# A change to a kernel

A Trainium2 kernel in raw Bass. Each change is traced through the code before it is run; then its result is given, and at the end why.

## The inputs

From the reference program:

~~~python
D_MODEL = 1024
BATCH = 1
SEQ = 512
DEPTH = 1
CHUNK = 64
Q_BLOCK = 128
N_MEM = 256
EPS = 1e-6
SB_HD = 128
SB_HEADS = D_MODEL // SB_HD
SB_W = SB_HEADS * SB_HD
ML_HEADS = 4
ML_HD = D_MODEL // ML_HEADS
ML_W = ML_HEADS * ML_HD
X_HEADS = 4
X_HD = D_MODEL // X_HEADS
X_W = X_HEADS * X_HD
CONV_W = 4
D_FF = 4 * D_MODEL
N_BRANCH = 3
IN_SIZES = (SB_W, SB_W, SB_W, ML_W, ML_W, ML_W, ML_W, ML_HEADS, ML_HEADS, X_W, N_BRANCH * D_MODEL)
IN_SPLITS = tuple(int(v) for v in np.cumsum(IN_SIZES)[:-1])
N_IN = int(sum(IN_SIZES))
GRID_W = 64
CTX_LEN = 256
N_BRANCH_2 = 4
MIX_WIDTH = D_MODEL // N_BRANCH_2
POOL_WINDOWS = (2, 4, 8, 16)
POOL_GROUPS = len(POOL_WINDOWS)
FNET_GROUPS = 4
HYENA_ORDER = 2
HYENA_BANDS = 16
HYENA_POS_DIM = 1 + 2 * HYENA_BANDS
HYENA_FILTER_HIDDEN = 64
HYENA_DECAY_TARGET = 1e-2
HYENA_FAST_DECAY = 0.3
HYENA_SLOW_DECAY = 1.5
HYENA_DECAY_SHIFT = 0.05
SHORT_CONV = 3
NA_HEAD_DIM = 64
NA_HEADS = MIX_WIDTH // NA_HEAD_DIM
NA_WIN_H = 8
def setup_inputs(seed=0):
    out = dict(first_inputs(seed))
    for name, value in second_inputs(seed + 1).items():
        if name != "x":
            out[name + "_2"] = value
    return out
def setup_inputs(seed=0):
    import zlib
    import numpy as np
    out = dict(_drawn_inputs(seed))
    spreads = {}
    factors = {'g_mix': 4.226,
     'b_gate': 8.0,
     'conv_b': 64.0,
     'ml_norm_g': 8.0,
     'g_mem': 8.0,
     'q_norm_g': 8.0,
     'k_norm_g': 8.0,
     'g_mlp': 3.335,
     'ctx_2': 6.533,
     'c_ctx_2': 3.08,
     'b_mod_2': 8.0,
     'norm1_g_2': 8.0,
     'norm2_g_2': 40.668,
     'pool_scale_2': 59.437,
     'hyena_conv_b_2': 29.659,
     'hyena_filt_w1_2': 6.187,
     'hyena_filt_b1_2': 8.0,
     'hyena_filt_w2_2': 5.972,
     'hyena_filt_b2_2': 8.0,
     'hyena_filt_w3_2': 5.218,
     'hyena_filt_b3_2': 39.774,
     'hyena_freq_2': 8.0,
     'na_rpb_2': 200.0,
     'ffn_conv_b_2': 200.0,
     'final_norm_g_2': 25.722}
    for name, (base, spread) in spreads.items():
        noise = np.random.default_rng([zlib.crc32(name.encode()), seed]).standard_normal(out[name].shape)
        drawn = base * np.exp(spread * noise) if base else spread * noise
        out[name] = jnp.asarray(drawn.astype(out[name].dtype))
    for name, factor in factors.items():
        out[name] = (out[name] * factor).astype(out[name].dtype)
    return out
~~~

## The kernel

This version passes the check below. Parts that the changes do not touch are left out, as marked.

~~~python
from contextlib import ExitStack
import numpy as np
import concourse.bass as bass
from concourse import mybir
F32 = mybir.dt.float32
F32R = mybir.dt.float32r
ALU = mybir.AluOpType
ACT = mybir.ActivationFunctionType
AX = mybir.AxisListType.X
P = 128
D = 1024
KT = D // P
S = 512
TT = S // P
M = 256
MT = M // P
EPS = 1e-6
SB_HEADS, SB_HD = 8, 128
ML_HEADS, ML_HD = 4, 256
X_HEADS, X_HD = 4, 256
FF_TILES = 4 * D // P
MIX = 256
GATES2 = 4
NA_HEADS, NA_HD = 4, 64
GRID = 64
# ... lines 26 to 30 left out
SLOTS = 4
# ... lines 32 to 37 left out
COL_AT, NCOLS = {}, 0
# ... lines 39 to 47 left out
class Counter:
    def __init__(self, sem, step=1):
        self.sem, self.step, self.n = sem, step, 0
# ... lines 51 to 72 left out
        self.prog, self.n, self.chunks = prog, n, chunks
        self.bodies, self.per, self.base, self.marks, self.heads = {}, {}, {}, {}, {}
class Engine:
    def __init__(self, prog, sem):
        self.prog, self.steps, self.counter = prog, [], Counter(sem)
    def do(self, emit, *waits, counter=None):
# ... lines 79 to 81 left out
        for w in waits:
# ... lines 83 to 86 left out
        if loop:
            waits = [w for w in waits if isinstance(w, Last) or w.loop is loop]
        def step(e, j):
            newest = {}
            for w in waits:
                back = 0
                if isinstance(w, Last):
                    if w.pending:
                        if w.name not in w.pending.marks:
                            continue
                        back, w = 1, w.pending.marks[w.name]
                    elif w.event is None:
                        continue
                    else:
                        w = w.event
                value, at = w.value(j, loop, back), w.reached(loop, back)
                if w.counter not in newest or at > newest[w.counter][0]:
                    newest[w.counter] = at, value
            for c, (_, value) in newest.items():
                if not isinstance(value, int) or value > 0:
                    e.wait_ge(c.sem, value)
            emit(e, j).then_inc(counter.sem, counter.step)
# ... lines 109 to 113 left out
class Program:
    def __init__(self):
        self.loop, self.marks, self.chunk = None, {}, 0
# ... lines 117 to 124 left out
    def mark(self, name, event):
        (self.loop.marks if self.loop else self.marks)[name] = event
        return event
    def last(self, name):
        if self.loop is None:
            return Last(self.marks.get(name))
        if name in self.loop.marks:
            return Last(self.loop.marks[name])
        return Last(self.marks.get(name), pending=self.loop, name=name)
    def loop_of(self, n, chunks, describe):
        if n == 0:
            return
        loop = self.loop = Loop(self, n, chunks)
        first = self.chunk
        describe()
        assert self.chunk == first + chunks and chunks % SLOTS == 0
        self.chunk = first + chunks * n
        self.loop = None
        for counter, per in loop.per.items():
            counter.n = loop.base[counter] + per * n
        self.marks.update(loop.marks)
        for engine, body in loop.bodies.items():
            def run(e, _, body=body, engine=engine):
                heads = {}
                for w in loop.heads.get(engine, []):
                    heads[w.counter] = max(heads.get(w.counter, 0), w.value(0, None))
                for c, value in heads.items():
                    if value > 0:
                        e.wait_ge(c.sem, value)
                if n == 1:
                    for s in body:
                        s(e, 0)
                else:
                    with e.Fori(0, n) as j:
                        for s in body:
                            s(e, j)
            engine.steps.append(run)
class Machine:
    def __init__(self, nc, total_chunks, stream):
        self.nc, self.prog, self.total, self.stream, self.loaded = nc, Program(), total_chunks, stream, 0
        sem = nc.alloc_semaphore
        self.pe, self.act, self.dve = (Engine(self.prog, sem(n)) for n in ("pe_done", "act_done", "dve_done"))
# ... lines 167 to 174 left out
        self.bank = [nc.alloc_psum_tensor(f"bank{b}", [P, 512], F32) for b in range(8)]
    def place(self, name, kib, shape, dtype=F32):
        return self.nc.alloc_sbuf_tensor_at(name, shape, dtype, offset=self.base + int(kib * 1024))
# ... lines 178 to 185 left out
    def take(self, matmuls, *waits, later=None):
# ... lines 187 to 193 left out
        return self.pe.do(lambda e, j: matmuls(e, j, self.whi[slot], self.wlo[slot]),
                          self.chunk_event(self.lo_split, c), *waits, counter=self.used)
# ... lines 196 to 231 left out
    def fetch(self, name, dst, src, *waits):
        self.load_chunks(self.prog.chunk + SLOTS)
        return self.sp.do(lambda e, j: e.dma_start(dst, src), *waits, counter=Counter(self.nc.alloc_semaphore(name), 16))
    def bank_free(self, b):
        return self.prog.last(f"bank{b} free")
    def free_bank(self, b, event):
        self.prog.mark(f"bank{b} free", event)
    def product_tile(self, b, hi, lo, *waits, cols=S, later=None):
        def mm(e, j, whi, wlo):
            out = self.bank[b][:, 0:cols]
            for k in range(KT):
                w = slice(k * P, (k + 1) * P)
                e.matmul(out, whi[:, w], hi[:, k, 0:cols], start=(k == 0), stop=False)
                e.matmul(out, whi[:, w], lo[:, k, 0:cols], start=False, stop=False)
                i = e.matmul(out, wlo[:, w], hi[:, k, 0:cols], start=False, stop=(k == KT - 1))
            return i
        return self.take(mm, self.bank_free(b), *waits, later=later)
    def before_group(self):
        self.split_high(self.prog.chunk + LEAD)
    def product_group(self, hi, lo, ready, cols=S):
        c, slots = self.prog.chunk, [(self.prog.chunk + i) % SLOTS for i in range(4)]
        self.prog.chunk += 4
        waits = [Event(self.lo_split, c + i + 1) for i in range(4)] + [self.bank_free(b) for b in slots]
        def mm(k, slot):
            def one(e, j):
                out, w = self.bank[slot][:, 0:cols], slice(k * P, (k + 1) * P)
                e.matmul(out, self.whi[slot][:, w], hi[:, k, 0:cols], start=(k == 0), stop=False)
                e.matmul(out, self.whi[slot][:, w], lo[:, k, 0:cols], start=False, stop=False)
                return e.matmul(out, self.wlo[slot][:, w], hi[:, k, 0:cols], start=False, stop=(k == KT - 1))
            return one
        for k in range(KT - 1):
            for slot in slots:
                self.pe.do(mm(k, slot), ready[k], *waits)
                waits = []
        used = [(slot, self.pe.do(mm(KT - 1, slot), ready[KT - 1], counter=self.used)) for slot in slots]
        for i in range(4, 4 + LEAD):
            if c + i < self.total:
                self.split_high(c + i)
        return used
    def product_rows(self, banks, hi, lo, k0, nk, width, total_k, *waits, later=None):
        def mm(e, j, whi, wlo):
            for t, b in enumerate(banks):
                tok = slice(t * P, (t + 1) * P)
                out = self.bank[b][:, 0:width]
                for n in range(nk):
                    k, w = k0 + n, slice(n * width, (n + 1) * width)
                    e.matmul(out, hi[:, k, tok], whi[:, w], start=(k == 0), stop=False)
                    e.matmul(out, lo[:, k, tok], whi[:, w], start=False, stop=False)
                    i = e.matmul(out, hi[:, k, tok], wlo[:, w], start=False, stop=(k == total_k - 1))
            return i
        if k0 == 0:
            waits = (*waits, *(self.bank_free(b) for b in banks))
        return self.take(mm, *waits, later=later)
    def split(self, hi, lo, src, *waits):
        a = self.act.do(lambda e, j: e.activation(hi(j), src(j), ACT.Copy), *waits)
        return self.dve.do(lambda e, j: e.tensor_tensor(lo(j), src(j), hi(j).bitcast(F32), ALU.subtract), a)
def program(nc, t):
# ... lines 289 to 291 left out
    prog, last, mark, place, bank = m.prog, m.prog.last, m.prog.mark, m.place, m.bank
    consts = place("consts", 48, [P, len(CONSTS), P])
    cols = place("cols", 53.5, [P, NCOLS])
    small = place("small", 55, [P, 256])
    C = {n: consts[:, i, :] for i, n in enumerate(CONSTS)}
    ident, ones = C["ident"], C["ones"]
    epsc = small[:, 255:256]
    def col(name, i=0):
        return cols[:, COL_AT[name] + i:COL_AT[name] + i + 1]
    hhi, hlo = place("hhi", 56, [P, KT, S], F32R), place("hlo", 72, [P, KT, S], F32R)
# ... lines 302 to 306 left out
    mod_row_sb, mod_row_x = place("mod_row_sb", 183.25, [P, 256]), place("mod_row_x", 203, [P, 256])
    mod = place("mod", 206.625, [P, 48, 2])
# ... lines 309 to 313 left out
    eps_set = dve.do(lambda e, j: e.memset(epsc, EPS))
    class Norm:
        def __init__(self, name, src, n, at, bufs=2, sums=7):
            self.name, self.src, self.n, self.bank, self.squared = name, src, n, sums, []
            self.sq = [place(f"{name}_sq{i}", at + i * n / 256, [P, n]) for i in range(bufs)]
            self.r = place(f"{name}_r", at + bufs * n / 256, [P, n])
        def square(self, k, *ready):
            q = self.sq[k % len(self.sq)]
            self.squared.append((k, act.do(lambda e, j: e.activation(q[:], self.src[:, k, 0:self.n], ACT.Square),
                                           *ready, last(f"{self.name} sq{k % len(self.sq)} read"))))
        def add(self):
            k, a = self.squared.pop(0)
            q = self.sq[k % len(self.sq)]
            self.sum = pe.do(lambda e, j: e.matmul(bank[self.bank][:, 0:self.n], ones, q[:], start=(k == 0), stop=(k == KT - 1)),
                             a, got_consts, m.bank_free(self.bank))
            mark(f"{self.name} sq{k % len(self.sq)} read", self.sum)
        def root(self):
            n, r = self.n, self.r
            a = act.do(lambda e, j: e.activation(r[:], bank[self.bank][:, 0:n], ACT.Sqrt, bias=epsc, scale=1.0 / D), self.sum, eps_set)
            m.free_bank(self.bank, a)
# ... lines 334 to 351 stand in the diff
    x = dve.do(lambda e, j: e.tensor_tensor(cact, csg, cin, ALU.mult), a)
    a = act.do(lambda e, j: e.activation(crhs[:, :, 0:2], cact, ACT.Copy), x)
    c_ready = dve.do(lambda e, j: e.tensor_tensor(crhs[:, :, 2:4], cact, crhs[:, :, 0:2].bitcast(F32), ALU.subtract), a)
    def mod_pair(b, row, at, *waits, later=None):
        for c in range(2):
            def mm(e, j, whi, wlo, c=c):
                for n in range(4):
                    k, w = 4 * c + n, slice(n * 256, (n + 1) * 256)
                    e.matmul(bank[b][0:4, 0:256], crhs[:, k, :], whi[:, w], start=(k == 0), stop=False, skip_group_check=True)
                    i = e.matmul(bank[b][0:2, 0:256], crhs[:, k, 0:2], wlo[:, w], start=False, stop=(k == KT - 1), skip_group_check=True)
                return i
            used = m.take(mm, c_ready, *([m.bank_free(b)] if c == 0 else []), later=later)
        made = []
        def copy():
            made.append(dve.do(lambda e, j: e.tensor_copy(row[0:4, :], bank[b][0:4, 0:256]), used, last("mod row read"), *waits))
        def turn():
            def both(e, j):
                for i in range(2):
                    ins = e.matmul(bank[b][:, 256 + 4 * i:260 + 4 * i], row[:, i * P:(i + 1) * P], ident[:, 0:4], start=True, stop=True)
                return ins
            made.append(mark("mod row read", pe.do(both, made[0], got_consts)))
        def add():
            m.free_bank(b, dve.do(lambda e, j: e.tensor_reduce(mod[:, bass.ds(at(j), 2), :], bank[b][:, 256:264].rearrange("p (t s w) -> p t w s", t=2, s=2),
                                                               AX, ALU.add), made[1]))
        return copy, turn, add
    def run_all(steps):
        for step in steps:
            step()
        steps.clear()
    def raw_tile(b, dst, *waits, on_act=None):
        w = m.product_tile(b, hhi, hlo, h_ready, later=on_act)
        store = lambda: m.free_bank(b, act.do(lambda e, j: e.activation(dst(j), bank[b][:], ACT.Copy), w, *waits))
        if on_act is None:
            store()
        else:
            on_act.append(store)
    def dve_now():
        return Event(dve.counter, dve.counter.n)
    def act_now():
        return Event(act.counter, act.counter.n)
    def pe_now():
        return Event(pe.counter, pe.counter.n)
    def used_now():
        return Event(m.used, m.used.n)
    norm = Norm("norm_mix", x0, S, 136)
# ... lines 397 to 401 left out
    h_tiles = norm.tiles(hhi, hlo, lambda k: col("g_mix", k), None)
# ... lines 403 to 411 left out
    def tiles_to(dst, scale, hi, lo, base=0, cols_=S, count=SLOTS):
# ... lines 413 to 419 left out
        for k0 in range(0, KT, nk):
            w = m.product_rows(list(range(toks)), hi, lo, k0, nk, width, KT, h_ready)
        for tt in range(toks):
            m.free_bank(tt, store(tt, bank[tt][:, 0:width], w))
    for u, (b, w) in enumerate(m.product_group(hhi, hlo, h_tiles)):
        m.free_bank(b, act.do(lambda e, j, u=u, b=b: e.activation(q[:, u, :], bank[b][:], ACT.Copy, scale=SB_HD ** -0.5), w, h_ready))
# ... lines 426 to 438 left out
    def sb_head():
        ks = dve.do(lambda e, j: e.tensor_copy(kst[:], k_[:, j, :]), sb_in, last("sb kst read"))
# ... lines 441 to 444 left out
        on_act = []
# ... lines 446 to 471 left out
        copy, turn, add = mod_pair(2, mod_row_sb, lambda j: j * 2, later=on_act)
# ... lines 473 to 484 left out
    def stored_gates(first, raw, bhi, blo, bias, sig=sig, prod=prod):
        y_ready, raw_in = dve_now(), act_now()
        def body():
            for u in range(SLOTS):
                b, half = prog.chunk % 4, u % 2
# ... lines 490 to 492 left out
                if first:
                    x = dve.do(lambda e, j, b=b, u=u, half=half: e.tensor_tensor(resid[:, j * SLOTS + u, :], bank[b][:], sig[half][:], ALU.mult), w, g)
                    m.free_bank(b, x)
                else:
                    x = dve.do(lambda e, j, b=b, half=half: e.tensor_tensor(prod[:], bank[b][:], sig[half][:], ALU.mult), w, g, last("prod read"))
                    m.free_bank(b, x)
                    mark("prod read", dve.do(lambda e, j, u=u: e.tensor_tensor(resid[:, j * SLOTS + u, :], resid[:, j * SLOTS + u, :], prod[:], ALU.add), x))
                mark(f"sig{half} read", x)
        prog.loop_of(2, SLOTS, body)
    def colj(name, i):
        return cols[:, bass.ds(i + COL_AT[name], 1)]
    stored_gates(True, resid, yhi, ylo, lambda i: colj("b_gate", i))
    sb_done = used_now()
    mqk = place("ml_qk", 104, [P, 2 * KT, S])
    mq, mk = mqk[:, 0:KT, :], mqk[:, KT:2 * KT, :]
    hm = place("ml_hm", 120, [P, ML_HEADS, TT, ML_HD])
    mv = place("ml_v", 136, [P, TT, ML_HEADS, ML_HD + 1])
    wgt = place("ml_w", 152.25, [P, 1280])
    pmat = place("ml_p", 157.25, [P, 1280])
    kst2 = place("ml_kst", 162.25, [P, 2, S])
# ... lines 513 to 519 stand in the diff
    mgate = place("ml_gate", 174.5, [P, KT, S])
    hst = place("ml_hst", 152.25, [P, TT, ML_HD])
    rows = [place(f"ml_row{i}", 156.25 + 2 * i, [P, S]) for i in range(2)]
    ml_sig = [place(f"ml_sig{i}", 162.25 + 2 * i, [P, S]) for i in range(2)], place("ml_prod", 166.25, [P, S])
    mhi, mlo = place("ml_yhi", 104, [P, KT, S], F32R), place("ml_ylo", 136, [P, KT, S], F32R)
    for i in range(2):
        zero = dve.do(lambda e, j, i=i: e.memset(pad[i][:, 0:3], 0.0), sb_done)
    onescol = dve.do(lambda e, j: e.memset(mv[:, :, :, ML_HD:ML_HD + 1], 1.0), sb_done)
    bi = prog.chunk % 4
    wi = m.product_tile(bi, hhi, hlo, h_ready)
    bf = prog.chunk % 4
    wf = m.product_tile(bf, hhi, hlo, h_ready)
    f1 = act.do(lambda e, j: e.activation(r_f[:], bank[bf][:], ACT.Identity, bias=col("b_f")), wf, sb_done)
    i1 = act.do(lambda e, j: e.activation(r_i[:], bank[bi][:], ACT.Identity, bias=col("b_i")), wi, sb_done)
# ... lines 534 to 536 left out
    a = act.do(lambda e, j: e.activation(r_t[:], r_t[:], ACT.Exp, scale=-1.0), a)
    a = act.do(lambda e, j: e.activation(r_t[:], r_t[:], ACT.Ln, bias=1.0), a)
    x = dve.do(lambda e, j: e.scalar_tensor_tensor(r_f[:], r_f[:], 0.0, r_t[:], ALU.min, ALU.subtract), a)
    x1 = dve.do(lambda e, j: e.memset(r_a[:], 1.0), sb_done)
    x = dve.do(lambda e, j: e.tensor_tensor_scan(r_t[:], r_a[:], r_f[:], 0.0, ALU.mult, ALU.add), x, x1)
    x = dve.do(lambda e, j: e.tensor_tensor(r_i[:], r_i[:], r_t[:], ALU.subtract), x)
    x = dve.do(lambda e, j: e.tensor_tensor_scan(r_f[:], r_a[:], r_i[:], 0.0, ALU.mult, ALU.max), x)
    x = dve.do(lambda e, j: e.tensor_tensor(r_t[:], r_t[:], r_f[:], ALU.add), x)
    acol = small[:, 0:16].rearrange("p (t h) -> p t h", t=TT)
    gcol = small[:, 16:32].rearrange("p (t h) -> p t h", t=TT)
    gate_rows = x
    rows_in = act_now()
    def conv_tiles(dst, first):
        for u in range(SLOTS):
            b, p = prog.chunk % 4, u % 2
            w = m.product_tile(b, hhi, hlo, h_ready)
            a = act.do(lambda e, j, b=b, p=p: e.activation(pad[p][:, 3:S + 3], bank[b][:], ACT.Copy), w, zero, last(f"pad{p} read"))
            m.free_bank(b, a)
            x = dve.do(lambda e, j, u=u, p=p: e.tensor_scalar(acc[p][:], pad[p][:, 0:S], colj("conv_w", j * SLOTS + (u + first)),
                                                              colj("conv_b", j * SLOTS + (u + first)), ALU.mult, ALU.add), a, last(f"acc{p} read"))
            for tap in range(1, 4):
# ... lines 558 to 567 stand in the diff
        conv_tiles(mqk, 0)
        for u in range(2):
            act.do(lambda e, j, u=u: e.activation(mo[:, j * 2 + u, :], mo[:, j * 2 + u, :], ACT.Sigmoid), act_now())
    prog.loop_of(4, SLOTS, with_out_gates)
    conv_done = dve_now()
    for tt in range(TT):
        ta = pe.do(lambda e, j, tt=tt: e.transpose(bank[4][:, tt * P:(tt + 1) * P], r_i[:, tt * P:(tt + 1) * P], ident), gate_rows, m.bank_free(4))
        tg = pe.do(lambda e, j, tt=tt: e.transpose(bank[5][:, tt * P:(tt + 1) * P], r_t[:, tt * P:(tt + 1) * P], ident), gate_rows, m.bank_free(5))
    ac = act.do(lambda e, j: e.activation(acol, bank[4][:].rearrange("p (t c) -> p t c", t=TT)[:, :, 0:ML_HEADS], ACT.Copy), tg)
    m.free_bank(4, ac)
    gc = act.do(lambda e, j: e.activation(gcol, bank[5][:].rearrange("p (t c) -> p t c", t=TT)[:, :, 0:ML_HEADS], ACT.Exp, scale=-1.0), tg)
    m.free_bank(5, gc)
    ml_in = act_now()
    ssq = small[:, 32:48]
    den = small[:, 48:52]
    rden = small[:, 52:56]
    def ml_head():
        sl = dve.do(lambda e, j: e.tensor_copy(selst[:], consts[:, j + CONSTS.index("sel0"), :]), last("selst read"))
        ks = dve.do(lambda e, j: e.tensor_copy(kst2[:], mk[:, bass.ds(j * 2, 2), :]), conv_done, last("ml kst read"))
        mx = pe.do(lambda e, j: e.matmul(bank[3][:], selst[:], r_f[:], start=True, stop=True), sl, ml_in, m.bank_free(3))
# ... lines 588 to 596 left out
        on_act = []
# ... lines 598 to 601 left out
        for c in range(TT):
            a = act.do(lambda e, j, c=c: e.activation(wgt[:, diag(c)], dg[:, c, :], ACT.Exp, bias=small[:, bass.ds(j + c * 4, 1)]),
                       d, ac, last("wgt read"))
            if c < TT - 1:
                a = act.do(lambda e, j, c=c: e.activation(wgt[:, CUT[c] + P:CUT[c + 1]], bank[3][:, (c + 1) * P:S], ACT.Exp,
                                                          bias=small[:, bass.ds(j + c * 4, 1)]))
# ... lines 608 to 628 left out
        copy, turn, add = mod_pair(2, mod_row, lambda j: j * 2 + 16, later=on_act)
# ... lines 630 to 641 left out
    def ml_out():
        pairs = [mod_pair(i, mod_row, lambda j, i=i: j * 4 + (24 + 2 * i)) for i in range(2)]
        for hh in range(2):
# ... lines 645 to 648 left out
            for c in range(2):
                b = 4 + 2 * hh + c
                def turn(e, j, b=b, c=c):
                    for i in range(TT):
                        ins = e.transpose(bank[b][:, i * P:(i + 1) * P], hst[:, i, c * P:(c + 1) * P], ident)
                    return ins
                tr = pe.do(turn, x, m.bank_free(b))
                tile = lambda j, hh=hh, c=c: j * 4 + (2 * hh + c)
                y = dve.do(lambda e, j, c=c, b=b, tile=tile: e.scalar_tensor_tensor(rows[c][:], bank[b][:], colj("ml_norm_g", tile(j)), mo[:, tile(j), :],
                                                                                    ALU.mult, ALU.mult), tr, v_read, last(f"row{c} read"))
                m.free_bank(b, y)
                mark(f"row{c} read", m.split(lambda j, tile=tile: mhi[:, tile(j), :], lambda j, tile=tile: mlo[:, tile(j), :], lambda j, c=c: rows[c][:], y))
            mark("hst turned", tr)
            pairs[hh][1]()
            pairs[hh][2]()
    prog.loop_of(ML_HEADS // 2, SLOTS, ml_out)
    stored_gates(False, mgate, mhi, mlo, lambda i: colj("b_gate", i + 8), *ml_sig)
    ml_done = used_now()
    mem = place("x_mem", 104, [P, KT, M])
    memhi, memlo = place("x_memhi", 112, [P, KT, M], F32R), place("x_memlo", 120, [P, KT, M], F32R)
    xk = place("x_k", 128, [P, KT, M])
# ... lines 670 to 676 stand in the diff
    xp = place("x_p", 186, [P, TT, M])
    xpt = place("x_pt", 190, [P, MT, S])
    xr = place("x_r", 194, [P, S])
# ... lines 680 to 749 stand in the diff
        qs = dve.do(lambda e, j: e.tensor_copy(xqst[:], xq[:, bass.ds(j * 2, 2), :]), rq_set, last("xqst read"))
        vs = dve.do(lambda e, j: e.tensor_copy(xvst[:], xv[:, :, bass.ds(j * X_HD, X_HD)]), last("xvst read"))
        for tt in range(TT):
            def logits(e, j, tt=tt):
                for k in range(2):
                    i = e.matmul(bank[4 + tt][:, 0:M], xqst[:, k, tt * P:(tt + 1) * P], xk[:, j * 2 + k, :], start=(k == 0), stop=(k == 1))
                return i
            lg = pe.do(logits, qs, m.bank_free(4 + tt))
            x = dve.do(lambda e, j, tt=tt: e.tensor_reduce(mxs[:, tt:tt + 1], bank[4 + tt][:, 0:M], AX, ALU.max), lg, last("mxs read"))
        mark("xqst read", lg)
        on_act = []
        for k in range(2):
            raw_tile(k, lambda j, k=k: xgate[:, j * 2 + k, :], mem_done, on_act=on_act)
        x = dve.do(lambda e, j: e.scalar_tensor_tensor(nb, mxs, -1.0, small[:, bass.ds(j * 4 + 68, 4)], ALU.mult, ALU.mult), x, last("nb read"))
        mark("mxs read", x)
        for tt in range(TT):
            a = act.do(lambda e, j, tt=tt: e.activation(xp[:, tt, :], bank[4 + tt][:, 0:M], ACT.Exp, bias=nb[:, tt:tt + 1],
                                                        scale=small[:, bass.ds(j * 4 + (68 + tt), 1)], accum_out=rsum[:, tt:tt + 1]), x, last("xp read"))
# ... lines 768 to 771 left out
        for tt in range(TT):
            x2 = dve.do(lambda e, j, tt=tt: e.tensor_scalar(xp[:, tt, :], xp[:, tt, :], rinv[:, tt:tt + 1], None, ALU.mult), x)
        for mt in range(MT):
            def turn(e, j, mt=mt):
                for tt in range(TT):
                    i = e.transpose(bank[4 + mt][:, tt * P:(tt + 1) * P], xp[:, tt, mt * P:(mt + 1) * P], ident)
                return i
# ... lines 779 to 782 left out
        copy, turn, add = mod_pair(2, mod_row_x, lambda j: j * 2 + 40, later=on_act)
# ... lines 784 to 796 left out
    prog.loop_of(X_HEADS, SLOTS, x_head)
    stored_gates(False, xgate, xhi, xlo, lambda i: colj("b_gate", i + 16))
    x_done = used_now()
    mixhi, mixlo = place("mixhi", 104, [P, KT, S], F32R), place("mixlo", 120, [P, KT, S], F32R)
    m.before_group()
    gated = dve_now()
    mix_tiles = [m.split(lambda j, k=k: mixhi[:, k, :], lambda j, k=k: mixlo[:, k, :], lambda j, k=k: resid[:, k, :], gated, x_done) for k in range(KT)]
    mix_ready = mix_tiles[-1]
    got_x = m.fetch("in_x_again", resid[:], t["xT"], mix_ready)
    gsc = small[:, 100:148]
    x = dve_now()
    for w in range(2):
        x = dve.do(lambda e, j, w=w: e.tensor_tensor(mod[:, :, w], mod[:, :, w], cols[:, COL_AT["b_mod"]:COL_AT["b_mod"] + 48], ALU.add), x)
    SH1, SC1, G1, SH2, SC2, G2 = range(0, 48, 8)
    for at, which, gain, scale in ((0, 0, "norm1_g", SC1), (8, 1, "norm1_g", SC1), (16, 0, "norm2_g", SC2)):
        mod_ready = dve.do(lambda e, j, at=at, which=which, gain=gain, scale=scale: e.scalar_tensor_tensor(
            gsc[:, at:at + 8], mod[:, scale:scale + 8, which], 1.0, cols[:, COL_AT[gain]:COL_AT[gain] + 8], ALU.add, ALU.mult), x)
    ctx = place("ctx", 136, [P, KT, M])
    chi, clo = place("ctxhi", 144, [P, KT, M], F32R), place("ctxlo", 152, [P, KT, M], F32R)
    kctx = place("kctx", 198.25, [P, 2, M])
# ... lines 817 to 823 stand in the diff
            b, w = group[i]
        else:
            b = prog.chunk % 4
            w = m.product_tile(b, mixhi, mixlo, mix_ready)
        if i in (1, 2):
            for k in range(4 * (i - 1), 4 * i):
                ctx_norm.square(k, got_ctx)
                ctx_norm.add()
        x = dve.do(lambda e, j, i=i, b=b: e.tensor_tensor(resid[:, i, :], bank[b][:], resid[:, i, :], ALU.add), w, got_x)
        m.free_bank(b, x)
        if i:
            norm.add()
        norm.square(i, x)
# ... lines 837 to 861 stand in the diff
    ft = [place(f"ff_t{i}", 172 + 2 * i, [P, S]) for i in range(2)]
    def up_tiles(ready, free, first=0, group=None):
        for u in range(SLOTS):
            b, p = prog.chunk % 4, u % 2
            if group:
                b, w = group[u]
            else:
                w = m.product_tile(b, hhi, hlo, ready)
            a = act.do(lambda e, j, b=b, p=p: e.activation(fr[p][:], bank[b][:], ACT.Relu), w, last(f"fr{p} read"))
            m.free_bank(b, a)
            x = dve.do(lambda e, j, p=p: e.tensor_tensor(ft[p][:], fr[p][:], fr[p][:], ALU.mult), a, last(f"ft{p} read"))
            mark(f"fr{p} read", x)
            mark(f"ft{p} read", m.split(lambda j, u=u: uhi[:, j * SLOTS + (first + u), :], lambda j, u=u: ulo[:, j * SLOTS + (first + u), :], lambda j, p=p: ft[p][:], x, free))
    def down(hi, lo, nk, ready, finish, beside=()):
        for n in range(nk // 2):
            def mm(e, j, whi, wlo, n=n):
                for o in range(4):
                    for kk in range(2):
                        k, w = 2 * n + kk, slice((kk * 4 + o) * P, (kk * 4 + o + 1) * P)
                        e.matmul(bank[o][:], whi[:, w], hi[:, k, :], start=(k == 0), stop=False)
# ... lines 882 to 890 left out
    for half in range(2):
# ... lines 892 to 902 left out
    norm = Norm("norm_tokens", resid, S, 182, bufs=4)
# ... lines 904 to 930 left out
    def sine(dst, ps, bias, *waits):
        f = cols[0:64, COL_AT["freq"]:COL_AT["freq"] + 1]
        x = dve.do(lambda e, j: e.tensor_scalar(fa[:], ps, bias, f, ALU.add, ALU.mult), *waits)
# ... lines 934 to 955 left out
        for tt in range(TT):
# ... lines 957 to 979 left out
        for tt in range(TT):
# ... lines 981 to 1005 left out
    h_tiles = norm.tiles(hhi, hlo, lambda k: gsc[:, k:k + 1], lambda k: mod[:, SH1 + k, 0:1], ff_done)
# ... lines 1007 to 1060 left out
    for i in range(14):
        if i == 0:
            group = m.product_group(hhi, hlo, h_tiles)
        for steps in list(beside) if i >= 3 else ():
# ... lines 1065 to 1071 left out
        if HY <= i < NQ:
            stored = act.do(lambda e, j, b=b: e.activation(hpad[:, 1:S + 1], bank[b][:], ACT.Copy), w, pad_zero, last("hpad read"))
            short_convolution(i - HY, stored)
        else:
            stored = act.do(lambda e, j, i=i, b=b: e.activation(pj[:, i, :], bank[b][:], ACT.Copy), w)
# ... lines 1077 to 1083 left out
    for k0 in (0, 4):
        w = m.product_rows([0, 1, 2, 3], hhi, hlo, k0, 4, MIX, KT, h_ready)
    for tt in range(TT):
        m.free_bank(tt, act.do(lambda e, j, tt=tt: e.activation(nv[:, tt, :], bank[tt][:, 0:MIX], ACT.Copy), w))
# ... lines 1088 to 1095 left out
    NE = 2 * ROWS - 2
    bias = place("na_bias", 178, [P, NA_HEADS, NE * GRID])
# ... lines 1098 to 1101 left out
    for tt in range(TT):
# ... lines 1103 to 1110 left out
    def position_chunk(s, n, parts, ready, later=None):
# ... lines 1112 to 1144 left out
    def hyena_order():
        turned = []
        for i, b in enumerate((2, 0)):
            def turn(e, j, i=i, b=b):
                for tt in range(TT):
                    ins = e.transpose(bank[b][:, tt * P:(tt + 1) * P], pj[:, HY + i, tt * P:(tt + 1) * P], ident)
                return ins
# ... lines 1152 to 1159 left out
        for dst in (zc, zs):
            on_act, used = [], []
# ... lines 1162 to 1179 left out
        def times(y, a1, b1, a2, b2, op, g, *waits):
            cs = lambda j: bass.ds(j * MIX, MIX)
            x = dve.do(lambda e, j: e.tensor_tensor(y[:, g, :], a1[:, g, :], b1[:, g, cs(j)], ALU.mult), *waits)
# ... lines 1183 to 1192 left out
        ready = product(zc, kr, zs, ks_, ALU.subtract, ych, ycl, yc)
        yield
        on_act = []
# ... lines 1196 to 1199 left out
        ready = product(zc, ks_, zs, kr, ALU.add, ysh, ysl, ys)
# ... lines 1201 to 1215 left out
    for hh in range(2):
        for i in range(2):
            q_zero = dve.do(lambda e, j, hh=hh, i=i: e.memset(qz[hh][i][:], 0.0), pj_done, spec_done)
    def mixers():
# ... lines 1220 to 1242 left out
        def outputs(hh, tq, probs):
            ph, at = slice(64 * hh, 64 * hh + 64), slice(tq * P, (tq + 1) * P)
            for b, k0, nk in ((6, 0, TT), (7, TT, MT)):
                def turn(e, j, b=b, k0=k0, nk=nk):
                    for k in range(nk):
                        ins = e.transpose(bank[b][:, k * P:(k + 1) * P], pr[:, (k0 + k) * P:(k0 + k + 1) * P], ident)
                    return ins
# ... lines 1250 to 1266 left out
        steps = [(hh, tq) for hh in range(2) for tq in range(TT)]
        scored = scores(*steps[0])
        for n, (hh, tq) in enumerate(steps):
# ... lines 1270 to 1285 left out
        m.split(lambda j, i=i: yhi2[:, i, :], lambda j, i=i: ylo2[:, i, :], lambda j, src=src: pj[:, src, :], *mixed, *mixed_pe)
# ... lines 1287 to 1319 left out
    norm = Norm("norm_ffn", resid, S, 138)
# ... lines 1321 to 1331 left out
    h_tiles = norm.tiles(hhi, hlo, lambda k: gsc[:, 16 + k:17 + k], lambda k: mod[:, SH2 + k, 0:1], merged)
# ... lines 1333 to 1340 left out
    def ffn_up(first, group=None):
# ... lines 1342 to 1371 left out
    norm = Norm("norm_final", resid, S, 192, bufs=4)
    def finish(group):
        def one(o, w):
            x = gated_add(G2, 4 * group + o, o, w)
            norm.square(4 * group + o, x)
            return x
        return one
    down(fhi, flo, FFN_TILES, f_ready, finish(0))
    down(fhi, flo, FFN_TILES, f_ready, finish(1), beside=[norm.add] * 4)
# ... lines 1381 to 1385 left out
    stored = []
# ... lines 1387 to 1403 left out
def stream_plan():
    plan = []
    full = list(range(KT))
    def tiles(w, first, n, ks=full):
        for i in range(n):
            plan.append((w, ks, first + i * P, P))
    def rows(w, first, width, n, k_tiles=KT):
        nk = CHUNK // width
        for i in range(n):
            for k0 in range(0, k_tiles, nk):
                plan.append((w, list(range(k0, k0 + nk)), first + i * width, width))
    sbq, sbk, sbv, mq, mk, mv, mo = (i * D for i in range(7))
    mi = 7 * D
    xq = mi + 2 * ML_HEADS
    gate = xq + D
    tiles("w_in", sbq, 8)
    tiles("w_in", sbk, 8)
    rows("w_in", sbv, 512, 2)
    for h in range(SB_HEADS):
        tiles("w_in", gate + h * P, 1)
        tiles("w_in", mo + h * P, 1)
        rows("w_mod", h * 256, 256, 1)
    tiles("w_sb_proj", 0, 8)
    tiles("w_i", 0, 1)
    tiles("w_f", 0, 1)
    rows("w_in", mv, 512, 2)
    tiles("w_in", mq, 8)
    tiles("w_in", mk, 8)
    for h in range(ML_HEADS):
        tiles("w_in", gate + D + h * ML_HD, 2)
# ... lines 1434 to 1443 stand in the diff
    tiles("w_x_proj", 0, 8)
    tiles("w_out", 0, 8)
    k_at = MIX * 6
    tiles("w_in_2", k_at, 2)
    rows("w_in_2", k_at + MIX, MIX, 1)
    for half in range(2):
        tiles("w_ff1", half * 2 * D, 16)
        for g in range(2):
            for n in range(FF_TILES // 4):
                k = half * (FF_TILES // 2) + 2 * n
                plan.append(("w_ff2", [k, k + 1], g * 512, 512))
    tiles("w_in_2", 0, 14)
    rows("w_in_2", k_at + MIX, MIX, 1)
    for mat in ("cos0", "sin0"):
        for n in range(2):
            plan.append((mat, "pairs", 2 * n, P))
    for mat in ("fcos", "fsin"):
        rows(mat, 0, 512, 1, TT)
# ... lines 1462 to 1479 left out
def shape_constants():
    f = np.float32
    r = np.arange(P)
    before = (r[:, None] < r[None, :])
# ... lines 1484 to 1498 left out
    lo, hi = np.clip(n[None] - win[:, None] // 2, 0, S), np.clip(n[None] - win[:, None] // 2 + win[:, None], 0, S)
# ... lines 1500 to 1511 left out
def kernel(**inputs):
# ... lines 1513 to 1517 left out
    def columns(v, n):
        return v.reshape(n, P).T
# ... lines 1520 to 1545 left out
    for dst, (name, ks, first, width) in zip(stream, plan):
# ... lines 1547 to 1574 left out
~~~

## The check

Each version is built for the chip and then run in the instruction-level simulator with its race detector on. The run must end, and the outputs must be finite and agree with the reference within bounds. A version can fail by a data race, a semaphore race, a deadlock, NaN or inf, wrong values, a read of memory that it has not written, or a refusal by the build. The simulator fills memory that was never written with NaN and refuses most reads of bytes that still belong to an earlier tile.

## Change 1, to the kernel above

~~~diff
--- before.py
+++ after.py
@@ -334,18 +334,30 @@
             self.rr = dve.do(lambda e, j: e.reciprocal(r[:], r[:]), a, got_cols)
         def tile(self, k, hi, lo, gain, shift, *waits):
             q, n, src, r, g = self.sq[k % len(self.sq)], self.n, self.src, self.r, gain(k)
+            s = None if shift is None else shift(k)
             x = dve.do(lambda e, j: e.scalar_tensor_tensor(q[:], src[:, k, 0:n], g, r[:], ALU.mult, ALU.mult),
                        self.rr, last(f"{self.name} sq{k % len(self.sq)} read"))
             if shift is None:
-                x = m.split(lambda j: hi[:, k, 0:n], lambda j: lo[:, k, 0:n], lambda j: q[:], x, *waits)
+                a = act.do(lambda e, j: e.activation(hi[:, k, 0:n], q[:], ACT.Copy), x, *waits)
             else:
-                s = shift(k)
                 a = act.do(lambda e, j: e.activation(hi[:, k, 0:n], q[:], ACT.Identity, bias=s), x, *waits)
-                x = dve.do(lambda e, j: e.scalar_tensor_tensor(lo[:, k, 0:n], q[:], s, hi[:, k, 0:n].bitcast(F32), ALU.add, ALU.subtract), a)
-            mark(f"{self.name} sq{k % len(self.sq)} read", x)
-            return x
-        def tiles(self, hi, lo, gain, shift, *waits):
-            return [self.tile(k, hi, lo, gain, shift, *waits) for k in range(KT)]
+            def low():
+                if shift is None:
+                    x = dve.do(lambda e, j: e.tensor_tensor(lo[:, k, 0:n], q[:], hi[:, k, 0:n].bitcast(F32), ALU.subtract), a)
+                else:
+                    x = dve.do(lambda e, j: e.scalar_tensor_tensor(lo[:, k, 0:n], q[:], s, hi[:, k, 0:n].bitcast(F32), ALU.add, ALU.subtract), a)
+                return mark(f"{self.name} sq{k % len(self.sq)} read", x)
+            return low
+        def tiles(self, hi, lo, gain, shift, *waits, after={}, ks=range(KT)):
+            events, low = [], None
+            for k in ks:
+                following = self.tile(k, hi, lo, gain, shift, *waits)
+                if low:
+                    events.append(low())
+                low = following
+                for step in after.get(k, ()):
+                    step()
+            return events + [low()]
     cin = cols[:, COL_AT["c"]:COL_AT["c"] + 16].rearrange("p (w k) -> p k w", w=2)
     cact, csg = (small[:, i:i + 16].rearrange("p (k w) -> p k w", w=2) for i in (184, 200))
     a = act.do(lambda e, j: e.activation(csg, cin, ACT.Sigmoid), got_cols)
@@ -513,7 +525,7 @@
     r_i, r_f, r_t, r_a = (place(n, at, [P, S]) for n, at in (("ml_i", 174.5), ("ml_f", 166.25), ("ml_t", 176.5), ("ml_a", 178.5)))
     pad = [place(f"ml_pad{i}", 152.25 + 2.25 * i, [P, S + 3]) for i in range(2)]
     acc = [place(f"ml_acc{i}", 156.75 + 2 * i, [P, S]) for i in range(2)]
-    csig = place("ml_csig", 160.75, [P, S])
+    csig = [place(f"ml_csig{i}", 160.75 + 2 * i, [P, S]) for i in range(2)]
     selst = place("ml_sel", 168.25, [P, P])
     dg = place("ml_dg", 168.75, [P, TT, P])
     sqst = [place(f"ml_sq{i}", 170.75 + i, [P, ML_HD]) for i in range(2)]
@@ -558,10 +570,15 @@
                 x = dve.do(lambda e, j, u=u, p=p, tap=tap: e.scalar_tensor_tensor(
                     acc[p][:], pad[p][:, tap:tap + S], colj("conv_w", j * SLOTS + (u + first + 16 * tap)), acc[p][:], ALU.mult, ALU.add), x)
             mark(f"pad{p} read", x)
-            a = act.do(lambda e, j, p=p: e.activation(csig[:], acc[p][:], ACT.Sigmoid), x, last("csig read"))
-            x = dve.do(lambda e, j, u=u, p=p: e.tensor_tensor(dst[:, j * SLOTS + u, :], acc[p][:], csig[:], ALU.mult), a, sb_done)
-            mark(f"acc{p} read", x)
-            mark("csig read", x)
+            a = act.do(lambda e, j, p=p: e.activation(csig[p][:], acc[p][:], ACT.Sigmoid), x, last(f"csig{p} read"))
+            def finish(u=u, p=p, a=a):
+                x = dve.do(lambda e, j: e.tensor_tensor(dst[:, j * SLOTS + u, :], acc[p][:], csig[p][:], ALU.mult), a, sb_done)
+                mark(f"acc{p} read", x)
+                mark(f"csig{p} read", x)
+            if u:
+                finish_last()
+            finish_last = finish
+        finish_last()
     prog.loop_of(2, SLOTS, lambda: rows_to(hhi, hlo, 512, TT, lambda tt, ps, w: act.do(
         lambda e, j: e.activation(mv[:, tt, bass.ds(j * 2, 2), 0:ML_HD], ps.rearrange("p (h d) -> p h d", h=2), ACT.Copy), w, sb_done)))
     def with_out_gates():
@@ -670,7 +687,7 @@
     xv = place("x_v", 136, [P, MT, D])
     xq = place("x_q", 144, [P, KT, S])
     xhi, xlo = place("x_yhi", 144, [P, KT, S], F32R), place("x_ylo", 160, [P, KT, S], F32R)
-    xsq = place("x_sq", 176, [P, 2, S])
+    xsq = [place(f"x_sq{i}", 176 + 4 * i, [P, 2, S]) for i in range(2)]
     xsqk = place("x_sqk", 200, [P, 2, M])
     xqst = place("x_qst", 180, [P, 2, S])
     xvst = place("x_vst", 184, [P, MT, X_HD])
@@ -680,70 +697,67 @@
     xs = [place(f"x_s{i}", 196 + 2 * i, [P, S]) for i in range(2)]
     got_mem = m.fetch("in_mem", mem[:], t["memT"], ml_done)
     dve.do(lambda e, j: e.memset(mod_row_x[:], 0.0), ml_done)
-    mem_pairs = []
     norm = Norm("norm_mem", mem, M, 196)
-    for k in range(KT):
-        norm.square(k, got_mem)
-        if k % 2 == 0:
-            mem_pairs.append(mod_pair(k // 2, mod_row_x, lambda j, k=k: 32 + k, ml_done))
-        norm.add()
+    columns_of = None
+    for h in range(X_HEADS):
+        for k in range(2):
+            b = 2 * (h % 2) + k
+            raw_tile(b, lambda j, i=2 * h + k: xq[:, i, :], ml_done)
+            squared = act.do(lambda e, j, k=k, b=b, h=h: e.activation(xsq[h % 2][:, k, :], bank[b][:], ACT.Square), last(f"xsq{h % 2} read"))
+            m.free_bank(b, squared)
+        copy, turn, add = mod_pair(4, mod_row_x, lambda j, h=h: 32 + 2 * h, ml_done)
+        if 1 <= h < 3:
+            for k in range(4 * (h - 1), 4 * h):
+                norm.square(k, got_mem)
+                norm.add()
+        if h == 2:
+            norm.root()
+        copy()
+        def columns(e, j, h=h):
+            for tt in range(TT):
+                for k in range(2):
+                    i = e.matmul(bank[5][:, tt:tt + 1], xsq[h % 2][:, k, tt * P:(tt + 1) * P], ones[:, 0:1], start=(k == 0), stop=(k == 1))
+            return i
+        c = mark(f"xsq{h % 2} read", pe.do(columns, squared, m.bank_free(5)))
+        m.free_bank(5, act.do(lambda e, j, h=h: e.activation(small[:, 68 + 4 * h:72 + 4 * h], bank[5][:, 0:TT], ACT.Sqrt, bias=epsc, scale=1.0 / X_HD), c))
+        turn()
+        add()
     m.before_group()
-    norm.root()
-    mem_tiles_ready = norm.tiles(memhi, memlo, lambda k: col("g_mem", k), None, ml_done)
-    mem_ready = dve_now()
-    for steps in mem_pairs:
-        for step in steps:
-            step()
-    def mem_tiles(dst, hi, lo, ready, scale=None):
-        for u in range(SLOTS):
-            b = prog.chunk % 4
-            w = m.product_tile(b, hi, lo, ready, cols=M)
-            m.free_bank(b, act.do(lambda e, j, u=u, b=b: e.activation(dst[:, SLOTS + u, :], bank[b][:, 0:M], ACT.Copy), w, ml_done))
-    for u, (b, w) in enumerate(m.product_group(memhi, memlo, mem_tiles_ready, cols=M)):
-        m.free_bank(b, act.do(lambda e, j, u=u, b=b: e.activation(xk[:, u, :], bank[b][:, 0:M], ACT.Copy), w, ml_done))
-    mem_tiles(xk, memhi, memlo, mem_ready)
-    def mem_rows():
-        for k0 in range(0, KT, 2):
-            w = m.product_rows([0, 1], memhi, memlo, k0, 2, 512, KT, mem_ready)
-        for tt in range(MT):
-            m.free_bank(tt, act.do(lambda e, j, tt=tt: e.activation(xv[:, tt, bass.ds(j * 512, 512)], bank[tt][:], ACT.Copy), w, ml_done))
-    prog.loop_of(2, SLOTS, mem_rows)
-    xk_done = act_now()
-    mem_done = used_now()
-    xgate = place("x_gate", 104, [P, KT, S])
+    mem_tiles = norm.tiles(memhi, memlo, lambda k: col("g_mem", k), None, ml_done)
+    mem_ready = mem_tiles[-1]
     gqk = small[:, 64:66]
     x = dve.do(lambda e, j: e.tensor_tensor(gqk, cols[:, COL_AT["q_norm_g"]:COL_AT["q_norm_g"] + 2],
                                             cols[:, COL_AT["k_norm_g"]:COL_AT["k_norm_g"] + 2], ALU.mult))
     gqk_set = dve.do(lambda e, j: e.tensor_scalar(gqk, gqk, X_HD ** -0.5, None, ALU.mult), x)
-    def x_norms(hh):
-        for k in range(2):
-            b = 2 * hh + k
-            raw_tile(b, lambda j, k=k, hh=hh: xq[:, j * 4 + (2 * hh + k), :], ml_done)
-            squared = act.do(lambda e, j, k=k, b=b: e.activation(xsq[:, k, :], bank[b][:], ACT.Square), last("xsq read"))
-            m.free_bank(b, squared)
-        a = act.do(lambda e, j: e.activation(xsqk[:], xk[:, bass.ds(j * 4 + 2 * hh, 2), :], ACT.Square), xk_done, last("xsqk read"))
+    group = m.product_group(memhi, memlo, mem_tiles, cols=M)
+    for i in range(KT):
+        b, w = group[i] if i < 4 else (prog.chunk % 4, m.product_tile(prog.chunk % 4, memhi, memlo, mem_ready, cols=M))
+        stored = act.do(lambda e, j, i=i, b=b: e.activation(xk[:, i, :], bank[b][:, 0:M], ACT.Copy), w, ml_done)
+        m.free_bank(b, stored)
+    def key_norm(h):
+        a = act.do(lambda e, j: e.activation(xsqk[:], xk[:, 2 * h:2 * h + 2, :], ACT.Square), stored, last("xsqk read"))
         def over_head(e, j):
             for k in range(2):
                 i = e.matmul(bank[4][:, 0:M], ones, xsqk[:, k, :], start=(k == 0), stop=(k == 1))
             return i
-        s_ = pe.do(over_head, a, m.bank_free(4))
-        mark("xsqk read", s_)
+        s_ = mark("xsqk read", pe.do(over_head, a, m.bank_free(4)))
         a = act.do(lambda e, j: e.activation(xr[:, 0:M], bank[4][:, 0:M], ACT.Sqrt, bias=epsc, scale=1.0 / X_HD), s_, last("xr read"))
         m.free_bank(4, a)
         x = dve.do(lambda e, j: e.reciprocal(xr[:, 0:M], xr[:, 0:M]), a)
         for k in range(2):
-            x = dve.do(lambda e, j, k=k: e.scalar_tensor_tensor(xk[:, j * 4 + (2 * hh + k), :], xk[:, j * 4 + (2 * hh + k), :], gqk[:, k:k + 1], xr[:, 0:M],
+            x = dve.do(lambda e, j, k=k: e.scalar_tensor_tensor(xk[:, 2 * h + k, :], xk[:, 2 * h + k, :], gqk[:, k:k + 1], xr[:, 0:M],
                                                                 ALU.mult, ALU.mult), x, gqk_set)
         mark("xr read", x)
-        def columns(e, j):
-            for tt in range(TT):
-                for k in range(2):
-                    i = e.matmul(bank[5][:, tt:tt + 1], xsq[:, k, tt * P:(tt + 1) * P], ones[:, 0:1], start=(k == 0), stop=(k == 1))
-            return i
-        c = pe.do(columns, squared, m.bank_free(5))
-        mark("xsq read", c)
-        m.free_bank(5, act.do(lambda e, j: e.activation(small[:, bass.ds(j * 8 + (68 + 4 * hh), 4)], bank[5][:, 0:TT], ACT.Sqrt, bias=epsc, scale=1.0 / X_HD), c))
-    prog.loop_of(X_HEADS // 2, SLOTS, lambda: [x_norms(hh) for hh in range(2)])
+    for half in range(2):
+        for k0 in range(0, KT, 2):
+            w = m.product_rows([2 * half, 2 * half + 1], memhi, memlo, k0, 2, 512, KT, mem_ready)
+            if k0 % 4 == 0:
+                key_norm(2 * half + k0 // 4)
+        for tt in range(MT):
+            b = 2 * half + tt
+            m.free_bank(b, act.do(lambda e, j, tt=tt, b=b, half=half: e.activation(xv[:, tt, half * 512:(half + 1) * 512], bank[b][:], ACT.Copy), w, ml_done))
+    mem_done = used_now()
+    xgate = place("x_gate", 104, [P, KT, S])
     rq_set = dve.do(lambda e, j: e.reciprocal(small[:, 68:84], small[:, 68:84]), act_now())
     mxs, nb, rsum, rinv = small[:, 84:88], small[:, 88:92], small[:, 92:96], small[:, 96:100]
     def x_head():
@@ -817,7 +831,6 @@
     vctx = place("vctx", 200.25, [P, MT, MIX])
     got_ctx = m.fetch("in_ctx", ctx[:], t["ctxT"], x_done, dve_now(), act_now())
     ctx_norm, norm = Norm("norm_ctx", ctx, M, 160, sums=6), Norm("norm_mlp", resid, S, 164)
-    ctx_tiles = []
     group = m.product_group(mixhi, mixlo, mix_tiles)
     for i in range(KT):
         if i < 4:
@@ -837,25 +850,23 @@
         if i == 2:
             ctx_norm.root()
         elif 3 <= i < 7:
-            for k in (2 * (i - 3), 2 * (i - 3) + 1):
-                ctx_tiles.append(ctx_norm.tile(k, chi, clo, lambda k: gsc[:, 8 + k:9 + k], lambda k: mod[:, SH1 + k, 1:2], mod_ready))
+            ctx_tiles = ctx_norm.tiles(chi, clo, lambda k: gsc[:, 8 + k:9 + k], lambda k: mod[:, SH1 + k, 1:2], mod_ready,
+                                       ks=(2 * (i - 3), 2 * (i - 3) + 1))
     norm.add()
     out_done = used_now()
     norm.root()
-    on_act, ctx_banks = [], (2, 3)
-    for i in range(2):
-        b = i
-        w = m.product_tile(b, chi, clo, ctx_tiles[-1], cols=M, later=on_act)
-        on_act.append(lambda i=i, b=b, w=w: m.free_bank(b, act.do(lambda e, j: e.activation(kctx[:, i, :], bank[b][:, 0:M], ACT.Copy), w)))
+    splits, stores, ctx_banks = [], [], (2, 3)
+    for b in range(2):
+        w = m.product_tile(b, chi, clo, ctx_tiles[-1], cols=M, later=splits)
+        stores.append(lambda b=b, w=w: m.free_bank(b, act.do(lambda e, j: e.activation(kctx[:, b, :], bank[b][:, 0:M], ACT.Copy), w)))
     for k0 in (0, 4):
-        w = m.product_rows(ctx_banks, chi, clo, k0, 4, MIX, KT, ctx_tiles[-1], later=on_act)
+        w = m.product_rows(ctx_banks, chi, clo, k0, 4, MIX, KT, ctx_tiles[-1], later=splits)
     for tt, b in enumerate(ctx_banks):
-        on_act.append(lambda tt=tt, b=b, w=w: m.free_bank(b, act.do(lambda e, j: e.activation(vctx[:, tt, :], bank[b][:, 0:MIX], ACT.Copy), w)))
-    on_act.pop(0)()
-    h_tiles = norm.tiles(hhi, hlo, lambda k: col("g_mlp", k), None, out_done)
+        stores.append(lambda tt=tt, b=b, w=w: m.free_bank(b, act.do(lambda e, j: e.activation(vctx[:, tt, :], bank[b][:, 0:MIX], ACT.Copy), w)))
+    splits[0]()
+    h_tiles = norm.tiles(hhi, hlo, lambda k: col("g_mlp", k), None, out_done,
+                         after={0: [splits[1]], 1: [stores[0]], 2: [splits[2]], 3: [stores[1], splits[3]], 4: [m.before_group], 5: stores[2:]})
     h_ready = h_tiles[-1]
-    run_all(on_act)
-    m.before_group()
     HALF = FF_TILES // 2
     uhi, ulo = place("ff_uhi", 104, [P, HALF, S], F32R), place("ff_ulo", 136, [P, HALF, S], F32R)
     fr = [place(f"ff_r{i}", 168 + 2 * i, [P, S]) for i in range(2)]
@@ -1434,10 +1445,11 @@
         rows("w_mod", 16 * P + h * 256, 256, 1)
     rows("w_mod", 24 * P, 256, 4)
     tiles("w_ml_proj", 0, 8)
-    rows("w_mod", 32 * P, 256, 4)
+    for h in range(X_HEADS):
+        tiles("w_in", xq + h * X_HD, 2)
+        rows("w_mod", 32 * P + h * 256, 256, 1)
     tiles("w_mem_kv", 0, 8)
     rows("w_mem_kv", D, 512, 2)
-    tiles("w_in", xq, 8)
     for h in range(X_HEADS):
         tiles("w_in", gate + 2 * D + h * X_HD, 2)
         rows("w_mod", 40 * P + h * 256, 256, 1)
~~~

### Trace

1. Hunks in order.
   - `Norm.tile` now returns `low`, a deferred DVE low-half write. `tiles` lags it by one tile and gains `after` and `ks`.
   - `csig` becomes two tiles, at 160.75 and 162.75 KiB.
   - `conv_tiles` defers its last multiply by one tile (`finish`).
   - `xsq` becomes two tiles, at 176 and 180.
   - The memory section is reordered: query tiles (banks 0-3), mod pairs (bank 4), `columns` (bank 5) and the norm sum (bank 7) come first. Memory keys and values follow, with `key_norm` (bank 4).
   - `ctx_norm.tile` becomes `ctx_norm.tiles` with pairs of `ks`.
   - The kctx/vctx splits and stores are interleaved into the MLP norm's tiles.
   - `stream_plan` is reordered to match.

2. `Norm.tiles`, two buffers. k=0 emits x0 on DVE and a0 on ACT, with no low. k=1 emits x1 and a1, then low0, which marks `sq0 read`. k=2 writes q0 and waits on `last("... sq0 read")`: has low0 been marked by then? It was called at the end of trip 1, so yes. k=3 needs low1, called after tile 2. k=7 needs low5, called after tile 6. The final `events + [low()]` gives 8 events. Each low waits on `a`, which waits on `x`, so a recycled q has no live reader. For k=0 and 1 the marks are still the PE sums from `add`. q, a and s are locals of each `tile` call, so no closure slips.

3. Is the hi half covered by a ready event? low_k waits on a_k, so `ready[k]` implies both halves, and `mem_tiles[-1]` implies all eight.

4. `csig[1]` spans 162.75 to 164.75. `ml_f` starts at 166.25, clear of it. `kst2` spans 162.25 to 166.25 and overlaps. Its first write is `tensor_copy(kst2[:]...)` waiting on `conv_done`, taken with `dve_now()` after the loop, so every csig read has ended. The first ACT write of csig[1] waits on the conv chain x, a DVE event later than all sb-phase DVE reads, and ACT passed `sb_done` at f1.

5. `conv_tiles` by hand. u=0 sets `finish_last`. u=1 runs its chain, then finish(0) marks acc0 and csig0. u=2 writes acc[0] after `last("acc0 read")`, which is finish(0). u=3 uses finish(1), and after the loop finish(3) runs. In the next hardware trip u=0 finds no acc0 mark in the loop yet, so it is pending with back 1. It resolves to the final mark, finish(2). For acc1 that is finish(3). `finish` binds u, p and a as defaults. The DVE issues chain(u=1) before finish(0), and chain(1) depends only on PE, on the ACT pad copy and on earlier DVE work, so no cycle forms.

6. Stream order. A 256-wide `rows` item over 8 k-tiles is taken by `mod_pair` as two chunks (four k each). Per head the code takes two `raw_tile` chunks and then two mod chunks. The plan has `tiles(..., xq + h*X_HD, 2)` then `rows("w_mod", 32*P + h*256, 256, 1)`. Columns 2h+k match `i=2 * h + k`. Then come 8 key tiles and 2×4 value chunks. The totals are 16+8+8=32 after and 8+8+8+8=32 before. The tuple `(prog.chunk % 4, m.product_tile(prog.chunk % 4, ...))` reads the chunk before it advances, so b is the bank actually written.

7. The new early writes. xq covers 144-160, where `mlo` reached 152 and hst and rows lay; `raw_tile(..., ml_done)` waits for the PE products that consumed mhi and mlo, and those waited on y_ready, which covers the DVE work. xsq covers 176-184, inside `mgate` (174.5-190.5). Could a gate tile still be unread? The sigmoid body is left out, but the writer is ACT, behind the `ml_done` wait. The mgate reader would be the sigmoid on the same ACT queue, and the Trainium skill's page "TensorE: Matmul & The Clock Gate" calls ACT strict FIFO.

8. `xsq[1]` (180-184) is exactly `xqst`. The writer of xqst waits on `rq_set`, a DVE step waiting on `act_now()`, hence on the bank-5 Sqrt for head 3, which waits on `columns`. All xsq reads are over. For h=2, `last("xsq0 read")` is head 0's `columns`, marked already.

9. Banks. Bank 4: `add()` frees it before the next `mod_pair(4)` asks, and key_norm frees it with its Sqrt. Bank 5 is freed by each Sqrt. Its groups run one after another, each closed before the next start, so cleared bits cost nothing. Bank 7 opens at k=0 (h=1) and closes at k=7 (h=2), and only then does `root` run. Within head 2 the DVE issues the reciprocal, then `copy`. The reciprocal needs ACT, then the PE sum, all issued without needing that `copy`.

10. `got_mem` is waited on by the ACT squares at h=1. The fetch follows only preloads up to chunk+SLOTS and `ml_done`, so it cannot depend on those squares.

11. `key_norm(h)` reads xk[2h:2h+2] after `stored`, the store of i=7, so earlier stores are complete. Calls are 0 and 1 in half 0, then 2 and 3 in half 1. The scale writes xk after the reciprocal, and so after the square's read. It waits on `gqk_set`.

12. Removed waits: `xk_done`, and the loop boundaries. xk, xv and xq are consumed in `x_head`. `qs` waits on rq_set. `vs` follows on the same DVE queue, past the `act_now()` wait that covers the xv stores. The PE logits wait on qs, a DVE count beyond the xk scalings. xgate (104-120) covers mem and memhi and is written after `mem_done`.

13. `ctx_tiles` gets two events per call, and only `[-1]` is used. It is the DVE's newest low, so it covers earlier pairs.

14. `splits`: two product tiles and two row chunks give four entries if `take` appends one per call. Those lines are left out; the former `on_act.pop(0)()` ran a split first, which agrees. Splits 0 to 3 run before `m.before_group` at k=4, so order is kept. The stores run at k=1, 3 and 5, all before the next `product_group` asks for banks. Could PE wait on a split stuck behind a store? Each store waits on the product of an equal or earlier chunk whose split is already on ACT. stores[1] needs tile c+1, and splits[3] comes after it but serves a chunk beyond c+3.

15. The riskiest new access is `xsq[1]` over mgate and xqst, closed by the in-order ACT queue behind `ml_done` and by `rq_set` waiting on `act_now()`. No fault follows from the printed lines. What remains is the unseen `take`, `split_high` and x_head lines. The forecast is a pass.

Verdict before the run: it passes the check (chance of passing: 84 in 100).

### Result

The version failed with a data race.

~~~text
RaceCondition: Single-core race (core 0)
WRITE(mod_row_x_73) without proper synchronization with prior op WRITE(mod_row_x_73) which is DVE instruction #361, but this WRITE is only synchronized with DVE instructions through #359.
Prior Instruction I-11580 : DVE Memset wait:S[chunk_used]>=122 out=[dt.float32@mod_row_x_73_set:[[256, 128], [1, 256]]] mode=Const constant=0  update:S[dve_done]++1
Current Instruction I-11583 : DVE TensorCopy wait:S[pe_done]>=200 out=[dt.float32@mod_row_x_73_set:[[256, 4], [1, 256]]] in=[dt.float32@bank4_set:[[512, 4], [1, 256]]]  update:S[dve_done]++1
~~~

## Trying a fix

The message says that the `TensorCopy` from bank 4 into `mod_row_x` writes bytes of the memset, DVE instruction #361, while its waits cover DVE instructions only through #359. The memset's event is thrown away. The copy in `mod_pair` waits for `used`, `last("mod row read")` and `ml_done`. At h=0 the mark is the memory-gate turn of an earlier section, and the PE products behind `used` need nothing from the memset. Queue order on DVE does not order the two writes. The change set this off by moving `copy()` from after the norm's tiles, where later DVE steps had been waited for, to the first head. The repair can give the copy the memset's own event. Passing it through `*waits` reaches exactly the row write, and `turn` inherits it through `made[0]`. Later heads and `x_head` follow the previous turn.

~~~diff
--- before.py
+++ after.py
@@ -697,5 +697,5 @@
     xs = [place(f"x_s{i}", 196 + 2 * i, [P, S]) for i in range(2)]
     got_mem = m.fetch("in_mem", mem[:], t["memT"], ml_done)
-    dve.do(lambda e, j: e.memset(mod_row_x[:], 0.0), ml_done)
+    row_zero = dve.do(lambda e, j: e.memset(mod_row_x[:], 0.0), ml_done)
     norm = Norm("norm_mem", mem, M, 196)
     columns_of = None
@@ -706,5 +706,5 @@
             squared = act.do(lambda e, j, k=k, b=b, h=h: e.activation(xsq[h % 2][:, k, :], bank[b][:], ACT.Square), last(f"xsq{h % 2} read"))
             m.free_bank(b, squared)
-        copy, turn, add = mod_pair(4, mod_row_x, lambda j, h=h: 32 + 2 * h, ml_done)
+        copy, turn, add = mod_pair(4, mod_row_x, lambda j, h=h: 32 + 2 * h, ml_done, row_zero)
         if 1 <= h < 3:
             for k in range(4 * (h - 1), 4 * h):
~~~

The first copy now waits for the memset's DVE count, and the transpose matmul that reads all 128 rows waits for that copy. The memset is issued earlier on the same queue and needs only `ml_done`, so no deadlock can form. No tile, chunk or bank changes. The remaining risk is a second fault hidden by the early stop, in the reordered memory section or the interleaved splits. The printed waits there appear complete, so a pass is likely. Chance of passing: 79 in 100.

The patched version passed the check.

The run confirms that the copy lacked the memset's event, and it shows no second fault; the patched version was not run on a chip. The patch cures the fault. `row_zero` adds order between the memset and the row copies, and the heads after the first already had it through the turns. Nothing of the change is given up. The cause's "memory-gate turn" is wrong: the mark is the modulation-row turn in `ml_out`.

## Why change 1 failed

The deciding rule is the message's: program order on DVE does not order two writes; a wait or an explicit drain must cover the first.

Before the change, the tile multiplies of `norm.tiles(...)` waited on `self.rr`, a later `dve_done` count than the memset's, so the copy was covered by a wait on its own queue.

Chip harm is unclear. The Trainium skill's page "VectorE: DVE Perf Modes" measures stale same-engine read-after-write and describes a pipeline flush between operations; the pair here is two writes. The h=0 matmuls also come before the copy, so an overlap is unlikely; not run.

The trace in hindsight. No step visited the memset of `mod_row_x`. Step 1 lists mod pairs only by bank 4, and step 9 checks `add()` and bank 4 without the `row` tile. Step 12 names the waits lost as "`xk_done`, and the loop boundaries" and misses the one lost by moving `copy()` ahead of `norm.root()` and `norm.tiles(...)`. Step 15 then ranks `xsq[1]` as the riskiest access, and no step asks what orders the unnamed memset event with its first overwriter. Steps 7 and 15 also close the overlap with `mgate` by the strict FIFO order of the ACT queue instead of by a wait, the kind of cover that the message refuses for two DVE writes; the patched version's pass shows no fault there, but it does not make queue order a sufficient reason.

The printed lines were enough: the memset's event is discarded, and `ml_done` is a `used_now()` event older than the memset. The chunk totals of step 6 and the `csig` placement of step 4 hold on recount.

To carry over. When a consumer is moved earlier on its own queue, list which intervening waits had covered a discarded initialisation event such as a memset, and check that the first instruction to overwrite or read those bytes is still covered by a wait, its own or an earlier one on its queue, for a count that includes that event.
